# A change to a kernel

A Trainium2 kernel in raw Bass. Each change is traced through the code before it is run; then its result is given, and at the end why.

## The inputs

From the reference program:

~~~python
D_MODEL = 1024
BATCH = 1
SEQ = 1024
DEPTH = 2
DEC_BATCH = 8
DEC_SEQ = 4
PAST_LEN = 1024
PAGE_SIZE = 128
N_SELF = DEPTH // 2
MLSTM_HEADS = 8
MLSTM_DK = D_MODEL // 16
MLSTM_DV = D_MODEL // 8
MLSTM_CHUNK = 128
SB_HEADS = 16
SB_HEAD_DIM = D_MODEL // SB_HEADS
SB_BLOCK = 128
SB_BIAS_INIT = -6.0
D_FF = 4 * D_MODEL
EPS = 1e-6
kernel_name = 'yoco_mlstm_stickbreak_step'
_drawn_inputs = setup_inputs
def setup_inputs(seed: int = 0) -> dict:
    key = jax.random.key(seed)
    ks = jax.random.split(key, 24)
    f32 = jnp.float32
    n_pages = PAST_LEN // PAGE_SIZE
    n_used = DEC_BATCH * n_pages
    n_phys = n_used + (n_used + 3) // 4
    n_cross = DEPTH - N_SELF
    in_a = 2 * MLSTM_HEADS * MLSTM_DK + 2 * MLSTM_HEADS * MLSTM_DV + 2 * MLSTM_HEADS
    sbw = SB_HEADS * SB_HEAD_DIM
    def nrm(k, shape, scale=1.0):
        return jax.random.normal(k, shape, f32) * scale
    def gain(k, shape):
        return 1.0 + 0.02 * jax.random.normal(k, shape, f32)
    page_table = jax.random.permutation(ks[7], n_phys)[:n_used].reshape(DEC_BATCH, n_pages).astype(jnp.int32)
    return {
        'x_prompt': nrm(ks[0], (BATCH, SEQ, D_MODEL)),
        'x_sample': nrm(ks[1], (DEC_BATCH, DEC_SEQ, D_MODEL)),
        'state_c': nrm(ks[2], (N_SELF, DEC_BATCH, MLSTM_HEADS, MLSTM_DK, MLSTM_DV), 0.1),
        'state_n': nrm(ks[3], (N_SELF, DEC_BATCH, MLSTM_HEADS, MLSTM_DK), 0.1),
        'state_m': nrm(ks[4], (N_SELF, DEC_BATCH, MLSTM_HEADS)),
        'cache_k': nrm(ks[5], (n_phys, PAGE_SIZE, SB_HEADS, SB_HEAD_DIM)),
        'cache_v': nrm(ks[6], (n_phys, PAGE_SIZE, SB_HEADS, SB_HEAD_DIM)),
        'page_table': page_table,
        'norm_mix': gain(ks[8], (DEPTH, D_MODEL)),
        'norm_mlp': gain(ks[9], (DEPTH, D_MODEL)),
        'w_in_a': nrm(ks[10], (N_SELF, D_MODEL, in_a), D_MODEL ** -0.5),
        'b_i': nrm(ks[11], (N_SELF, MLSTM_HEADS), 0.1),
        'b_f': 3.0 + 3.0 * jax.random.uniform(ks[12], (N_SELF, MLSTM_HEADS), f32),
        'head_norm_a': gain(ks[13], (N_SELF, MLSTM_HEADS, MLSTM_DV)),
        'w_out_a': nrm(ks[14], (N_SELF, MLSTM_HEADS * MLSTM_DV, D_MODEL), (MLSTM_HEADS * MLSTM_DV) ** -0.5),
        'norm_kv': gain(ks[15], (D_MODEL,)),
        'w_kv': nrm(ks[16], (D_MODEL, 2 * sbw), D_MODEL ** -0.5),
        'w_q_b': nrm(ks[17], (n_cross, D_MODEL, sbw), D_MODEL ** -0.5),
        'w_out_b': nrm(ks[18], (n_cross, sbw, D_MODEL), sbw ** -0.5),
        'sb_bias': SB_BIAS_INIT + 0.5 * jax.random.normal(ks[22], (n_cross, SB_HEADS), f32),
        'w_up': nrm(ks[19], (DEPTH, D_MODEL, D_FF), D_MODEL ** -0.5),
        'w_down': nrm(ks[20], (DEPTH, D_FF, D_MODEL), D_FF ** -0.5),
        'norm_final': gain(ks[21], (D_MODEL,)),
    }
def setup_inputs(seed=0):
    import zlib
    import numpy as np
    out = dict(_drawn_inputs(seed))
    spreads = {}
    factors = {'head_norm_a': 5.031,
     'norm_kv': 8.189,
     'norm_final': 7.521,
     'cache_k': 3.092,
     'norm_mlp': 3.968}
    for name, (base, spread) in spreads.items():
        noise = np.random.default_rng([zlib.crc32(name.encode()), seed]).standard_normal(out[name].shape)
        drawn = base * np.exp(spread * noise) if base else spread * noise
        out[name] = __import__('jax').numpy.asarray(drawn.astype(out[name].dtype))
    for name, factor in factors.items():
        out[name] = (out[name] * factor).astype(out[name].dtype)
    return out
~~~

## The kernel

This version passes the check below. Parts that the changes do not touch are left out, as marked.

~~~python
from contextlib import ExitStack
import concourse.bass as bass
from concourse import mybir
ALU = mybir.AluOpType
ACT = mybir.ActivationFunctionType
AX = mybir.AxisListType
F32 = mybir.dt.float32
F32R = mybir.dt.float32r
BF16 = mybir.dt.bfloat16
I32 = mybir.dt.int32
P = 128
D = 1024
KT = D // P
SEQ = 1024
SB, ST = 8, 4
NS = SB * ST
T = SEQ + NS
NT = 3
TW = T // NT
NC = SEQ // P
NB = NC + 1
HA, DK, DV = 8, 64, 128
HB, DH = 16, 64
DFF = 4096
EPS = 1e-6
PAGE, NPG = 128, 8
# ... lines 27 to 32 left out
def f32(ap):
    return ap.bitcast(F32)
# ... lines 35 to 39 left out
    def sem(self, name):
        self.sems.append(self.nc.alloc_semaphore(name=f"p{self.number}_{name}"))
        return self.sems[-1]
# ... lines 43 to 46 left out
        self.eng, self.sem, self.n, self.base = eng, sem, 0, 0
# ... lines 48 to 58 left out
    w.loaded = [sem("w_loaded0"), sem("w_loaded1")]
    w.hi, w.split, w.gained, w.pool_passed = sem("w_hi_ready"), sem("w_split"), sem("w_gained"), sem("w_pool_passed")
    w.tile_ready, w.tile_free = sem("tile_ready"), [sem(f"tile_free{t}") for t in range(NT)]
    return w
def weight_turns(eng, stages, panel):
    n = tiles = before = 0
    for turns, panels in stages:
        per, per_tiles = len(panels), sum(x[1] for x in panels)
        assert per % 2 == 0 or (turns == 1 and panels is stages[-1][1])
        def turn(i, last, n0=n, t0=tiles, panels=panels, per=per, per_tiles=per_tiles):
# ... lines 69 to 74 left out
        before = panels[-1][1]
# ... lines 76 to 78 left out
        n, tiles = n + per * turns, tiles + per_tiles * turns
# ... lines 80 to 94 left out
def split_panel(pool, m, w, n, slot, gain):
    pool.sem_inc(w.pool_passed, 1)
    if gain is not None:
        wv = m.wraw[slot][:, :].rearrange("p (k j) -> p k j", k=KT)
        pool.tensor_tensor(wv, wv, gain[:, :].unsqueeze(2).broadcast_to([P, KT, P]), ALU.mult).then_inc(w.gained, 1)
        pool.wait_ge(w.gained, n + 1)
        pool.sem_inc(w.pool_passed, 1)
    pool.tensor_copy(m.whi[slot][:, :], m.wraw[slot][:, :]).then_inc(w.hi, 1)
    pool.wait_ge(w.hi, n + 1)
    pool.tensor_tensor(m.wlo[slot][:, :], m.wraw[slot][:, :], f32(m.whi[slot][:, :]), ALU.subtract)\
        .then_inc(w.split, 1)
def weight_splits(pool, m, w, stages):
    def panel(i, n, in_slot, slot, tiles, src, gain=None):
# ... lines 108 to 115 left out
def head_loads(sp, m, head, w=None, panels=0):
    for slot, (ap, _) in enumerate(head.panels):
        if w is not None:
            sp.wait_ge(w.split, panels - (panels + slot + 1) % 2)
        load_panel(sp, m, head.w, slot, ap)
def head_splits(pool, m, head, w=None, tiles=(0, 0)):
    for slot, (_, gain) in enumerate(head.panels):
        pool.wait_ge(head.w.loaded[slot], 16)
        if w is not None:
            pool.wait_ge(w.tile_ready, tiles[slot])
        split_panel(pool, m, head.w, slot, slot, gain)
def dense_tile(pe, whi, wlo, nk, off, xhi, xlo, t, bank):
    width = 1024 // nk
    last = None
    for k in range(nk):
        wh, wl = whi[:, k * width + off:k * width + off + P], wlo[:, k * width + off:k * width + off + P]
        xh, xl = xhi[:, k, t * TW:(t + 1) * TW], xlo[:, k, t * TW:(t + 1) * TW]
        pe.matmul(bank[:, 0:TW], wh, xh, start=(k == 0), stop=False)
        pe.matmul(bank[:, 0:TW], wh, xl, start=False, stop=False)
        last = pe.matmul(bank[:, 0:TW], wl, xh, start=False, stop=(k == nk - 1))
    return last
def dense_panel(pe, m, w, n, slot, before, x_ready=None):
    pe.wait_ge(w.split, n + 1)
    for t in range(NT):
        if x_ready is not None:
            x_ready(t)
        pe.wait_ge(w.tile_free[t], before)
        dense_tile(pe, m.whi[slot], m.wlo[slot], KT, 0, m.xhi, m.xlo, t, m.bank[t]).then_inc(w.tile_ready, 1)
def dense_first(pe, m, w, n, slot, before, x, between=None, at=KT // 2, bank0=0):
    pe.wait_ge(w.split, n + 1)
    for t in range(NT):
        if before:
            pe.wait_ge(w.tile_free[t], before)
    for k in range(KT):
# ... lines 150 to 152 left out
        for t in range(NT):
            wh, wl = m.whi[slot][:, k * P:(k + 1) * P], m.wlo[slot][:, k * P:(k + 1) * P]
            xh, xl = m.xhi[:, k, t * TW:(t + 1) * TW], m.xlo[:, k, t * TW:(t + 1) * TW]
            pe.matmul(m.bank[bank0 + t][:, 0:TW], wh, xh, start=(k == 0), stop=False)
            pe.matmul(m.bank[bank0 + t][:, 0:TW], wh, xl, start=False, stop=False)
# ... lines 158 to 163 stand in the diff
    s.sum, s.ln, s.rs = sem("sum_of_squares"), sem("rms_ln"), sem("rms_ready")
    return s
def norm_act_hi(act, m, s, h, gain):
    for k in range(KT):
        act.activation(m.xhi[:, k, :], h[:, k, :], ACT.Copy, scale=1.0 if gain is None else gain[:, k:k + 1])\
            .then_inc(s.hi, 1)
# ... lines 170 to 173 left out
def norm_act(act, m, s, h, gain):
    norm_act_hi(act, m, s, h, gain)
    for k in range(KT):
        norm_square(act, m, s, h, k)
def norm_dve_lo(dve, m, s, h, gain):
    for k in range(KT):
        dve.wait_ge(s.hi, k + 1)
        dve.scalar_tensor_tensor(out=m.xlo[:, k, :], in0=h[:, k, :], scalar=1.0 if gain is None else gain[:, k:k + 1],
                                 in1=f32(m.xhi[:, k, :]), op0=ALU.mult, op1=ALU.subtract).then_inc(s.x, 1)
def norm_add(dve, m, s, k):
# ... lines 184 to 186 left out
    else:
        dve.wait_ge(s.acc, k)
        dve.tensor_tensor(m.acc[:, :], m.acc[:, :], m.sq[k % 2][:, :], ALU.add).then_inc(s.acc, 1)
# ... lines 190 to 193 left out
def norm_pe(pe, m, s, bank0=3):
    pe.wait_ge(s.acc, KT)
    for t in range(NT):
        pe.matmul(m.bank[bank0 + t][:, 0:TW], m.ones[:, :], m.acc[:, t * TW:(t + 1) * TW], start=True, stop=True)\
            .then_inc(s.sum, 1)
def norm_act_rs(act, m, s, bank0=3):
    for t in range(NT):
        act.wait_ge(s.sum, t + 1)
# ... lines 202 to 205 left out
def start(nc, m, own):
    AT_DVE = 3
    TO = [3, 6, NB]
    with ExitStack() as c:
# ... lines 210 to 243 left out
        def _(pool):
# ... lines 245 to 264 left out
            def split(slot):
# ... lines 266 to 281 left out
        def _(pe):
# ... lines 283 to 293 left out
            def gates(t):
                pe.wait_ge(w.split, 1)
                for k in range(KT):
                    pe.wait_ge(s.x, t * KT + k + 1)
                    wh, wl = m.whi[0][:, k * P:(k + 1) * P], m.wlo[0][:, k * P:(k + 1) * P]
                    xh, xl = m.xhi[:, k, t * TW:(t + 1) * TW], m.xlo[:, k, t * TW:(t + 1) * TW]
# ... lines 300 to 325 left out
        def _(act):
# ... lines 327 to 332 left out
            def high(t):
                ts = slice(t * TW, (t + 1) * TW)
# ... lines 335 to 339 left out
            def square(t):
                ts = slice(t * TW, (t + 1) * TW)
# ... lines 342 to 354 left out
        def _(dve):
# ... lines 356 to 359 left out
            def low(t):
                ts = slice(t * TW, (t + 1) * TW)
# ... lines 362 to 365 left out
            def add(t):
                dve.wait_ge(s.sq, t + 1)
                q, ts = squares[t].rearrange("p (k t) -> p k t", k=KT), slice(t * TW, (t + 1) * TW)
# ... lines 369 to 386 left out
def final(nc, m, own):
    SLOTS = 3
    with ExitStack() as c:
        rows = [own.tensor(f"y_rows{i}", [P, D]) for i in range(SLOTS)]
        gain = own.tensor("gain_rows", [P, D])
# ... lines 392 to 455 left out
def mixer_a(nc, m, own):
    HP = HA // 2
    GROUPS = [(0, 4), (4, 4), (8, 1)]
    DA = DV + 1
# ... lines 460 to 496 left out
    TURNS = [x for items in PLANS for x, _ in items if x[0] in ("k", "v", "out")]
    TURN_NO = {x: i for i, x in enumerate(TURNS)}
# ... lines 499 to 507 left out
    with ExitStack() as c:
# ... lines 509 to 540 left out
        turned, turn_read, turn_read_dve = own.sem("turned"), own.sem("turn_read"), own.sem("turn_read_dve")
# ... lines 542 to 555 left out
        TILES = sum(x[1] for x in panels)
# ... lines 557 to 602 left out
        def _(pe):
            def third(tau, part):
# ... lines 605 to 611 left out
                for kk in range(*THIRDS[part]):
                    wh, wl = m.whi[n % 2][:, kk * P:(kk + 1) * P], m.wlo[n % 2][:, kk * P:(kk + 1) * P]
                    xh, xl = m.xhi[:, kk, t * TW:(t + 1) * TW], m.xlo[:, kk, t * TW:(t + 1) * TW]
# ... lines 615 to 640 left out
            def spread(x):
# ... lines 642 to 645 left out
                if j < 2:
                    head = 2 * p + h2
# ... lines 648 to 650 left out
                else:
                    for h2 in range(2):
                        head, z = 2 * p + h2, m.bank[2][0:NS, h2 * NS:(h2 + 1) * NS]
# ... lines 654 to 673 left out
            def state_adds(p, x):
# ... lines 675 to 679 left out
                for i, cb in enumerate(range(*TRIO_P[x])):
                    for h2 in range(2):
                        last = pe.matmul(m.bank[7][hr(h2), i * DA:(i + 1) * DA], kw[:, cb, h2, :], vtok[:, cb, h2, :], start=True, stop=True,
                                         skip_group_check=True)
                last.then_inc(dc_ready, 1)
            def state_adds_sample(p, x):
# ... lines 686 to 690 left out
                for i, b in enumerate(range(*TRIO_S[x])):
                    for h2 in range(2):
                        last = pe.matmul(m.bank[2][hr(h2), i * DA:(i + 1) * DA], kws[:, h2, b, :], vtok[0:NS, NC, h2, :], start=True, stop=True,
                                         skip_group_check=True)
# ... lines 695 to 757 left out
        def _(act):
# ... lines 759 to 766 left out
            for r in (0, 32, 64):
                rows_, heads = slice(r, r + HA), m.identb[r:r + HA, r:r + HA]
# ... lines 769 to 897 left out
        def _(dve):
            step = Pipe(dve, chain)
            def read_out(tau):
                (p, panel), t = PANELS[(tau - TAU0) // NT], (tau - TAU0) % NT
                ts = slice(t * TW, (t + 1) * TW)
# ... lines 903 to 922 left out
            for t in range(NT):
                ts = slice(t * TW, (t + 1) * TW)
# ... lines 925 to 929 left out
            for t in range(NT):
                ts = slice(t * TW, (t + 1) * TW)
# ... lines 932 to 989 left out
            def weigh_queries(p, x):
                ts = slice(x * TW, (x + 1) * TW)
# ... lines 992 to 1010 left out
            def weigh_scores(p, j):
                dve.wait_ge(s_ready, 3 * p + j + 1)
                dve.wait_ge(kw_ready, 4 * p + 4)
                n, ts = (P, slice(512 * j, 512 * j + 512)) if j < 2 else (NS, slice(SEQ, T))
# ... lines 1015 to 1018 left out
            def add_states(p, x):
# ... lines 1020 to 1023 left out
                for i, cb in enumerate(range(*TRIO_P[x])):
                    add = m.bank[7][:, i * DA:(i + 1) * DA]
# ... lines 1026 to 1089 left out
def mixer_b(nc, m, own):
    PAIRS = HB // 2
    GROUPS = [(0, 4), (4, 4), (8, 1)]
    SLOTS, RING = NC, 8
    PB, PAGES = 8, 2
    HALF = NPG // 2
    TILE_AT = [7, 6, 5, 4, 3, 2, 1, 0]
    CHUNKS = [[(512, (t + 1) * P), (0, 512)] if t >= 4 else [(0, (t + 1) * P)] for t in TILE_AT]
    CHUNK0 = [sum(len(x) for x in CHUNKS[:n]) for n in range(SLOTS + 1)]
    PACKS = [[(c, min(2, t + 1 - 2 * c)) for c in range(t // 2, -1, -1)] for t in TILE_AT]
    PACK0 = [sum(len(x) for x in PACKS[:n]) for n in range(SLOTS + 1)]
# ... lines 1101 to 1105 left out
    WEIGHTS_AT, STORES_AT = {0: 4, 1: 5, 4: 6}, {2: "values", 6: "keys"}
    THIRDS_AT = [4, 2, 2, 2, 4, 4, 4, 5]
    THIRDS = [(0, 3), (3, 6), (6, 8)]
# ... lines 1109 to 1114 stand in the diff
            p, n = s // SLOTS - back, s % SLOTS + back * SLOTS
            if 0 <= p < PAIRS and n in table:
                out.append((p, table[n]))
        return out
    def turns_of(s):
        p, n = divmod(s, SLOTS)
        rows = [(kind, q, y) for q, kind in at(ROWS_AT, s) for y in range(3)]
        rows += [("new", q, g) for q, g in at(NEW_AT, s)]
        pages = [("page", p, (g, half, j)) for p, (g, half) in at(KEYS_AT, s) for j in range(SG)]
        last = s - PACK_AFTER
        packs = []
        if 0 <= last < SLOTS * PAIRS:
            p, n = divmod(last, SLOTS)
            packs = [("pack", p, (n, c)) for c in range(len(PACKS[n]))]
        sat = [("sat", p, (g, x)) for p, g in at(SAT_AT, s) for x in range(3)]
        out = []
# ... lines 1131 to 1136 stand in the diff
        sb = own.tensor
        q, k = [sb(f"q{i}", [P, T]) for i in range(2)], [sb(f"k{i}", [P, T]) for i in range(2)]
        vst = sb("v_next", [P, T])
# ... lines 1140 to 1148 left out
        ys = sb("y_sample_rows", [P, P])
        bias, nbias = sb("bias", [P, HB]), sb("minus_bias", [P, HB])
# ... lines 1151 to 1156 stand in the diff
        z_ready, gates_ready, scanned, a_ready = own.sem("z_ready"), own.sem("gates_ready"), own.sem("scanned"), own.sem("weights_ready")
        pv_ready, y_ok = own.sem("pv_ready"), own.sem("y_tile")
        page_in, v_used = [own.sem(f"pages_in{i}") for i in range(PB)], own.sem("value_pages_used")
        qd_ready, zs_done, gates_s = own.sem("q_sample_ready"), own.sem("zs_by_seq"), own.sem("gates_s_ready")
        scanned_s, as_ready = own.sem("scanned_s"), own.sem("weights_s_ready")
        pvs_done, ys_read, ys_ok = own.sem("pvs_by_seq"), own.sem("ys_rows_ready"), own.sem("ys_tile")
# ... lines 1163 to 1165 left out
        for pp in range(PAIRS):
# ... lines 1167 to 1192 left out
        def unit_no(p, n, x, h2):
            return 2 * (p * CHUNK0[SLOTS] + CHUNK0[n] + x) + h2
# ... lines 1195 to 1200 left out
        def _(eng):
            with nc.allow_non_contiguous_dma(reason="a row's bias, 8 KB"):
                eng.dma_start(bias[:, :], m.d["sb_bias"][0:1, :].broadcast_to([P, HB])).then_inc(landed, 16)
                for h2 in range(2):
                    src = m.d["sb_bias"][0].rearrange("(q h) -> h q", h=2)[h2:h2 + 1, :]
                    eng.dma_start(sbias[h2::2, :], src.broadcast_to([P // 2, PAIRS])).then_inc(landed, 16)
            def weights(n):
                if n >= 2:
                    eng.wait_ge(w.split, n - 1)
                eng.dma_start(m.wraw[n % 2][:, :].rearrange("p (k j) -> p k j", j=P), panels[n][0](0))\
                    .then_inc(w.loaded[n % 2], 16)
            for n in range(2, 4):
                weights(n)
            def load_page(l):
                p, kind, g, quarter, j = load_of(l)
                if l >= PB:
                    pu, was, gu, qu, ju = load_of(l - PB)
                    if was == "keys":
                        eng.wait_ge(turned, TURN_NO["page", pu, (gu, qu // 2, ju)] + 1)
                    else:
                        eng.wait_ge(v_used, (pu * 2 + gu) * QUARTERS + qu + 1)
# ... lines 1222 to 1224 left out
                eng.dma_start(pages[l % PB][:, :, :], src[:, part:part + PAGES, :]).then_inc(page_in[l % PB], 16)
# ... lines 1226 to 1228 left out
                loads += 1
            for slot in range(EARLY, LAST):
# ... lines 1231 to 1236 stand in the diff
                        load_page(loads)
                        loads += 1
                for p, kind in at(STORES_AT, slot):
                    rows, prompt, sample, stored = (vrow[p % 2], vp_d, vs_d, stored_v) if kind == "values" else (krow, kp_d, ks_d, stored_k)
                    eng.wait_ge(turn_read, TURN_NO[kind, p, 2] + 1)
                    if p:
# ... lines 1243 to 1249 stand in the diff
        @block.gpsimd
        def _(pool):
            pool.memset(qd[:, :, :], 0.0).then_inc(filled, 1)
            for n in range(2, len(panels)):
                pool.wait_ge(w.loaded[n % 2], (n // 2 + 1) * 16)
                pool.wait_ge(w.tile_ready, (n - 1) * NT)
# ... lines 1256 to 1262 stand in the diff
                tile, part = divmod(d, len(THIRDS))
                tau = (p + 1) * TILES + tile
                n, t = tau // NT, tau % NT
                bank = m.bank[tau % 2]
                if part == 0:
                    pe.wait_ge(w.split, n + 1)
                    pe.wait_ge(w.tile_free[0], tau - 1)
                for kk in range(*THIRDS[part]):
                    wh, wl = m.whi[n % 2][:, kk * P:(kk + 1) * P], m.wlo[n % 2][:, kk * P:(kk + 1) * P]
                    xh, xl = m.xhi[:, kk, t * TW:(t + 1) * TW], m.xlo[:, kk, t * TW:(t + 1) * TW]
                    pe.matmul(bank[:, 0:TW], wh, xh, start=(kk == 0), stop=False)
                    pe.matmul(bank[:, 0:TW], wh, xl, start=False, stop=False)
                    last = pe.matmul(bank[:, 0:TW], wl, xh, start=False, stop=(kk == KT - 1))
                if part == len(THIRDS) - 1:
                    last.then_inc(w.tile_ready, 1)
            def z(p, n, x):
                c0, c1 = CHUNKS[n][x]
                tile, u = TILE_AT[n], unit_no(p, n, x, 0)
                if n == 0 and x == 0:
                    pe.wait_ge(w.tile_free[0], p * TILES + 2 * NT)
# ... lines 1283 to 1292 left out
            def turn(x):
                no = TURN_NO[x]
                if no >= 2:
                    pe.wait_ge(turn_read, no - 1)
# ... lines 1297 to 1314 left out
                elif kind == "new":
                    pe.wait_ge(w.tile_free[0], p * TILES + 2 * NT)
                    pe.wait_ge(qd_ready, p * 2 + 2)
                    for j in range(SG):
                        pe.matmul(bank[quad(j), 0:NS], qd[:, SG * e + j, :], k[p % 2][:, SEQ:T], start=True, stop=False,
                                  skip_group_check=True)
                    last = pe.matmul(bank[:, 0:NS], m.identb[:, :], m.new_mask[:, e, :], start=False, stop=True,
                                     skip_group_check=True)
# ... lines 1323 to 1345 left out
            def follow(y):
                kind, p, e = y
                if kind == "page" and e[2] == SG - 1:
# ... lines 1349 to 1357 left out
                    for j in range(SG):
                        last = pe.matmul(m.bank[2][quad(j), :], qd[:, SG * g + j, :], kpT[j][:, :], start=True, stop=True,
                                         skip_group_check=True)
                    last.then_inc(zs_done, 1)
                elif kind == "pack":
# ... lines 1363 to 1365 left out
                    pe.wait_ge(turn_read, TURN_NO[y] + 1)
                    if x == 0 and (p or n):
                        pe.wait_ge(y_ok, p * SLOTS + n)
# ... lines 1369 to 1375 left out
            def values(p, g, quarter):
                if quarter == 0:
                    pe.wait_ge(turn_read, TURN_NO["sat", p, (g, 2)] + 1)
# ... lines 1379 to 1382 left out
                for i in range(PAGES):
                    for j in range(SG):
                        l = load_no(p, "values", g, quarter, j)
                        last = pe.matmul(m.bank[2][quad(j), 0:P], asT[:, quarter * PAGES + i, quad(j)], pages[l % PB][:, i, :],
                                         start=(quarter == 0 and i == 0), stop=False, skip_group_check=True)
                last.then_inc(v_used, 1)
                if quarter == QUARTERS - 1:
                    for j in range(SG):
                        last = pe.matmul(m.bank[2][quad(j), 0:P], asT[0:NS, NC, quad(j)], vrow[p % 2][0:NS, NC, :], start=False,
                                         stop=True, skip_group_check=True)
                    last.then_inc(pvs_done, 1)
            pending = []
# ... lines 1395 to 1402 stand in the diff
                if tiles:
                    z(p, n, 0)
                settle(0)
                for i, y in enumerate(turns_of(slot)):
                    turn(y)
                    settle(1)
                    pending.append(y)
# ... lines 1410 to 1415 stand in the diff
                        if x < len(quarters):
                            values(*quarters[x])
                    if i == LAST_AFTER:
                        for q, g in at(LAST_VALUES_AT, slot):
                            values(q, g, QUARTERS - 1)
                while fill:
                    third(p, d)
                    d, fill = d + 1, fill - 1
                settle(1 if 0 <= slot < SLOTS * PAIRS - 1 else 0)
                if len(turns_of(slot)) < 2 and lower:
                    z(p, n, 1)
                assert len(turns_of(slot)) > LAST_AFTER or not at(LAST_VALUES_AT, slot)
                placed = sum(len(x) for i, x in VALUES_AFTER.items() if i < len(turns_of(slot)))
                for y in quarters[placed:]:
                    values(*y)
            for e in range(NT, TILES):
                pe.wait_ge(w.split, e // NT + 1)
                if e >= NT + 2:
                    pe.wait_ge(w.tile_free[0], e - 1)
                slot = (e // NT) % 2
                dense_tile(pe, m.whi[slot], m.wlo[slot], KT, 0, m.xhi, m.xlo, e % NT, m.bank[e % 2])\
                    .then_inc(w.tile_ready, 1)
# ... lines 1438 to 1440 left out
            for slot in range(LAST):
# ... lines 1442 to 1444 left out
        def _(act):
            def gates(p, n, x, h2):
                c0, c1 = CHUNKS[n][x]
                act.wait_ge(z_ready, p * CHUNK0[SLOTS] + CHUNK0[n] + x + 1)
                u, head = unit_no(p, n, x, h2), 2 * p + h2
                if u >= RING:
                    pu, nu, xu, _ = UNITS[u - RING]
                    upper = len(CHUNKS[nu]) > 1 and xu == 0
                    act.wait_ge(turned, TURN_NO["pack", pu, (nu, len(PACKS[nu]) - (3 if upper else 1))] + 1)
                if x == 0 and u >= 2:
                    act.wait_ge(a_ready, u - 1)
                zb, skip = m.bank[3 + h2], int(c0 == 0)
                act.activation(a[u % RING][:, 0:c1 - c0], zb[:, 0:c1 - c0], ACT.Sigmoid, bias=bias[:, head:head + 1])
                act.activation(sticks[h2][:, c0 + skip - 1:c1 - 1], zb[:, skip:c1 - c0], ACT.Sigmoid,
                               bias=nbias[:, head:head + 1], scale=-1.0).then_inc(gates_ready, 1)
# ... lines 1460 to 1523 left out
            for slot in range(EARLY, LAST):
                p, n = divmod(slot, SLOTS)
                turns = turns_of(slot)
                tiles = 0 <= p < PAIRS
# ... lines 1528 to 1549 left out
        def _(dve):
            dve.wait_ge(spilled, 16 * KT)
            dve.wait_ge(s.rs, 1)
            def read_out(tau, bank):
                p, e = divmod(tau, TILES)
                j, t = divmod(e, NT)
                ts = slice(t * TW, (t + 1) * TW)
# ... lines 1557 to 1573 left out
            def chain_of(p, n, x):
                c0, c1 = CHUNKS[n][x]
                u = unit_no(p, n, x, 0)
                lo, hi = max(c0 - 1, 0), c1 - 1
# ... lines 1578 to 1598 left out
            def run_out(p, n):
                tile = TILE_AT[n]
                dve.wait_ge(pv_ready, p * PACK0[SLOTS] + PACK0[n + 1])
                dve.tensor_copy(m.h[:, p, tile * P:(tile + 1) * P], m.bank[7][:, 0:P]).then_inc(y_ok, 1)
# ... lines 1603 to 1612 left out
            for slot in range(LAST + 1):
# ... lines 1614 to 1620 left out
                if p < PAIRS - 1:
                    d = sum(THIRDS_AT[:n])
                    done = [(p + 1) * TILES + x // len(THIRDS) for x in range(d, d + THIRDS_AT[n]) if x % len(THIRDS) == len(THIRDS) - 1]
                if p < PAIRS:
# ... lines 1625 to 1627 left out
                if p < PAIRS and len(CHUNKS[n]) > 1:
                    chain_of(p, n, 1)
                for tau in done[1:]:
                    read_out(tau, m.bank[tau % 2])
                for pc, g in at(LATER_AT, slot):
                    chain_sample(pc, g, 0)
# ... lines 1634 to 1640 stand in the diff
        uhi = own.tensor("u_hi", [P, UT, T], F32R)
        ulo = own.tensor("u_lo", [P, UT, T], F32R)
        relu = [own.tensor(f"relu{t}", [P, TW], F32) for t in range(NT)]
        sqr = [own.tensor(f"relu_sq{t}", [P, TW], F32) for t in range(NT)]
        w, s = head.w, norm_sems(own.sem)
        y_hi, y_x = own.sem("y_hi_ready"), own.sem("y_split")
# ... lines 1647 to 1649 left out
        out_v = w_out.rearrange("(k p) (m j) -> m p k j", p=P, j=P)
        up_v = w_up.rearrange("(k p) (c u j) -> u c p k j", p=P, j=P, u=UT)
        down_v = w_down.rearrange("(c k p) (q j) -> q c p k j", k=UT, p=P, j=2 * P)
        QD = D // (2 * P)
        stages = [(KT // 2, [(lambda i, s_=s_: out_v[i * 2 + s_], NT) for s_ in range(2)]),
                  (CH, [(lambda i, u=u: up_v[u, i], NT) for u in range(UT)]
                   + [(lambda i, q=q: down_v[q, i], 2 * NT) for q in range(QD)])]
# ... lines 1657 to 1664 stand in the diff
            def behind(i, j):
                gather_page(nc, sp, m, i * (UT + QD) + j, m.d["cache_v"], m.v_pages, gathered)
            weight_loads(sp, m, w, stages, behind if gather else None)
            if after is not None:
                head_loads(sp, m, after, w, KT + CH * (UT + QD))
                for k in range(KT):
                    for t in range(NT):
                        sp.wait_ge(w.tile_free[t], USES_OUT + (CH - 1) * USES_C + UT + k + 1)
                    sp.dma_start(m.spill[k], m.h[:, k, :]).then_inc(after.spilled, 16)
            if gather:
                sp.wait_ge(gathered, 16 * SB * NPG)
        @block.gpsimd
        def _(pool):
            weight_splits(pool, m, w, stages)
            if after is not None:
                head_splits(pool, m, after, w, (TILES_OUT + CH * TILES_C - 2 * NT, TILES_OUT + CH * TILES_C))
        @block.tensor
        def _(pe):
# ... lines 1683 to 1699 stand in the diff
                    for k in range(KT):
                        last = out_matmuls(n, k, t)
                    last.then_inc(w.tile_ready, 1)
            dense_first(pe, m, w, KT, 0, USES_OUT, s.x, between=lambda: norm_pe(pe, m, s))
            def turn(i, first):
                for u in range(first, UT):
                    dense_panel(pe, m, w, i * (UT + QD) + (KT + u), u % 2, i * USES_C + (USES_OUT + u))
                for q in range(QD):
                    pe.wait_ge(w.split, i * (UT + QD) + (KT + UT + q + 1))
                    for mm in range(2):
                        for t in range(NT):
                            pe.wait_ge(w.tile_free[t], i * USES_C + (USES_OUT + UT + 2 * q + mm))
                            if q == 0 and mm == 0:
                                pe.wait_ge(u_ready, i * (UT * NT) + ((UT - 1) * NT + t + 1))
                            dense_tile(pe, m.whi[q % 2], m.wlo[q % 2], UT, mm * P, uhi, ulo, t, m.bank[t])\
                                .then_inc(w.tile_ready, 1)
            turn(0, 1)
            with pe.Fori(1, CH - norm_after) as i:
                turn(i, 0)
            if norm_after:
                turn(CH - 1, 0)
                def sums():
                    pe.wait_ge(w.tile_free[2], USES_OUT + CH * USES_C)
                    norm_pe(pe, m, after.s, 2)
                dense_first(pe, m, after.w, 0, 0, 0, after.s.x, between=sums, at=KT - 2, bank0=5)
        @block.scalar
        def _(act):
            def x_high(k):
                if k >= HALF:
# ... lines 1729 to 1738 stand in the diff
                    x_high(HALF)
                for t in range(NT):
                    act.wait_ge(w.tile_free[t], k + 1)
                norm_square(act, m, s, m.h, k)
                if k < HALF:
                    x_high(k)
            for k in range(HALF + 1, KT):
# ... lines 1746 to 1750 left out
            def turn(i):
                for u in range(UT):
                    for t in range(NT):
                        n = u * NT + t
                        toks = slice(t * TW, (t + 1) * TW)
                        act.wait_ge(w.tile_free[t], i * USES_C + (USES_OUT + u + 1))
                        act.activation(uhi[:, u, toks], relu[t][:, :], ACT.Square)
                        act.activation(sqr[t][:, :], relu[t][:, :], ACT.Square).then_inc(sq_ready, 1)
            with act.Fori(0, CH - norm_after) as i:
                turn(i)
            if norm_after:
                turn(CH - 1)
                for k in range(KT):
                    for t in range(NT):
                        act.wait_ge(w.tile_free[t], USES_OUT + (CH - 1) * USES_C + UT + k + 1)
                    act.activation(m.xhi[:, k, :], m.h[:, k, :], ACT.Copy).then_inc(after.s.hi, 1)
                    norm_square(act, m, after.s, m.h, k)
                norm_act_rs(act, m, after.s, 2)
        @block.vector
        def _(dve):
            def x_low(k):
                dve.wait_ge(s.hi, k + 1)
                for t in range(NT):
# ... lines 1774 to 1788 stand in the diff
                norm_add(dve, m, s, k)
                if k < HALF:
                    x_low(k)
            for k in range(HALF + 1, KT):
                x_low(k)
            dve.wait_ge(s.rs, 1)
            def turn(i, ending):
                for u in range(UT):
                    for t in range(NT):
                        n, toks = u * NT + t, slice(t * TW, (t + 1) * TW)
                        dve.wait_ge(w.tile_ready, i * TILES_C + (TILES_OUT + n + 1))
                        dve.scalar_tensor_tensor(out=relu[t][:, :], in0=m.bank[t][:, 0:TW], scalar=0.0, in1=m.rs[:, toks],
                                                 op0=ALU.max, op1=ALU.mult).then_inc(w.tile_free[t], 1)
                        dve.wait_ge(sq_ready, i * (UT * NT) + (n + 1))
                        dve.tensor_tensor(ulo[:, u, toks], sqr[t][:, :], f32(uhi[:, u, toks]), ALU.subtract)\
                            .then_inc(u_ready, 1)
                for k in range(KT):
                    for t in range(NT):
                        dve.wait_ge(w.tile_ready, i * TILES_C + (TILES_OUT + UT * NT + k * NT + t + 1))
                        ht = m.h[:, k, t * TW:(t + 1) * TW]
                        dve.tensor_tensor(ht, m.bank[t][:, 0:TW], ht, ALU.add).then_inc(w.tile_free[t], 1)
                    if ending:
                        dve.wait_ge(after.s.hi, k + 1)
                        dve.tensor_tensor(m.xlo[:, k, :], m.h[:, k, :], f32(m.xhi[:, k, :]), ALU.subtract).then_inc(after.s.x, 1)
# ... lines 1813 to 1825 left out
def program(nc, d):
    with ExitStack() as c:
# ... lines 1828 to 1832 left out
        m.xhi, m.xlo = sb("x_hi", [P, KT, T], F32R), sb("x_lo", [P, KT, T], F32R)
        m.wraw = [sb(f"w_raw{i}", [P, D]) for i in range(2)]
        m.whi = [sb(f"w_hi{i}", [P, D], F32R) for i in range(2)]
        m.wlo = [sb(f"w_lo{i}", [P, D], F32R) for i in range(2)]
# ... lines 1837 to 1848 left out
        m.g_mlp = [sb(f"g_mlp{l}", [P, KT]) for l in range(2)]
        m.g_kv = sb("g_kv", [P, KT])
        m.bank = [c.enter_context(nc.psum_tensor(f"bank{i}", [P, 512], F32)) for i in range(8)]
        m.spill = nc.dram_tensor("h_spill", [KT, P, T], F32, kind="Internal").ap()
        used, done = [0], []
        def phase(f, *args):
            used[0] += 1
            with ExitStack() as stack:
                own = Own(nc, stack, used[0])
                f(nc, m, own, *args)
                done.extend(own.sems)
# ... lines 1860 to 1866 left out
        out_panels = [[(slices(x[0], i), None) for i in range(2)] for x in (d["w_out_a"], d["w_out_b"])]
        first_panels = [[(last128, None), (slices(d["w_in_a"][0][:, 0:3072], 8), None)], out_panels[0],
                        [(slices(d["w_q_b"][0], 0), m.g_mix[1]), (slices(d["w_kv"], 0), m.g_kv)], out_panels[1]]
        owners = [Own(nc, c, f"w{i}") for i in range(4)]
        m.heads = [Head(own, panels) for own, panels in zip(owners, first_panels)]
# ... lines 1872 to 1883 stand in the diff
    import concourse.bacc as _bacc
    from concourse.bass_utils import run_bass_kernel_spmd as _run
    nc = _bacc.Bacc("TRN2", target_bir_lowering=False, num_devices=1, dynamic_dma_scratch_size=1024)
# ... lines 1887 to 1896 left out
~~~

## The check

Each version is built for the chip and then run in the instruction-level simulator with its race detector on. The run must end, and the outputs must be finite and agree with the reference within bounds. A version can fail by a data race, a semaphore race, a deadlock, NaN or inf, wrong values, a read of memory that it has not written, or a refusal by the build. The simulator fills memory that was never written with NaN and refuses most reads of bytes that still belong to an earlier tile.

## Change 1, to the kernel above

~~~diff
--- before.py
+++ after.py
@@ -158,6 +158,10 @@
             last = pe.matmul(m.bank[bank0 + t][:, 0:TW], wl, xh, start=False, stop=(k == KT - 1))
             if k == KT - 1:
                 last.then_inc(w.tile_ready, 1)
+def early_place(k):
+    return (k + KT // 2) % KT
+def first_bank(m, t):
+    return m.bank[t][:, 0:TW] if t < 2 else m.bank[7][:, P:P + TW]
 def norm_sems(sem):
     s = Fields()
     s.hi, s.x, s.sq, s.acc = sem("x_hi_ready"), sem("x_ready"), sem("square_ready"), sem("squares_added")
@@ -1109,6 +1113,7 @@
     TILES = 3 * NT
     assert sum(THIRDS_AT) == TILES * len(THIRDS)
     EARLY, LAST = -2, SLOTS * PAIRS + 1
+    OUT_FROM, OUT_K = SLOTS * (PAIRS - 1) + 5, PAIRS - 1
     def at(table, s, default=None):
         out = []
         for back in (-1, 0, 1):
@@ -1131,6 +1136,7 @@
         for i in range(max(len(pages), len(packs))):
             out += pages[i:i + 1] + packs[i:i + 1]
         return rows + out + sat + [("ys", p, g) for p, g in at(YS_AT, s)]
+    OUT_SKIP = sum(len(turns_of(s)) for s in range(OUT_FROM, LAST)) - OUT_K
     TURNS = [x for s in range(EARLY, LAST) for x in turns_of(s)]
     TURN_NO = {x: i for i, x in enumerate(TURNS)}
     with ExitStack() as c:
@@ -1151,6 +1157,8 @@
         sbias, nsbias = sb("bias_sample", [P, PAIRS]), sb("minus_bias_sample", [P, PAIRS])
         w, s = m.heads[2].w, m.heads[2].s
         spilled = m.heads[2].spilled
+        after = m.heads[3]
+        y_hi, y_x = own.sem("y_hi_ready"), own.sem("y_split")
         landed, filled, chain = own.sem("b_landed"), own.sem("fills"), own.sem("dve_step")
         turned, turn_read = own.sem("turned"), own.sem("turn_read")
         stored_v, stored_k = own.sem("v_rows_stored"), own.sem("k_rows_stored")
@@ -1231,6 +1239,8 @@
                 for p, n in at(WEIGHTS_AT, slot):
                     if 3 * p + n < len(panels):
                         weights(3 * p + n)
+                if slot == OUT_FROM - 2:
+                    head_loads(eng, m, after, w, 3 * PAIRS)
                 used = len(at(KEYS_AT, slot)) * 2 * SG + len(at(VALUES_AT, slot)) * SG * QUARTERS
                 for _ in range(used):
                     if loads < PAIRS * LOADS:
@@ -1243,7 +1253,6 @@
                         eng.wait_ge(stored, 32 * p)
                     eng.dma_start(prompt[p], rows[:, 0:NC, :]).then_inc(stored, 16)
                     eng.dma_start(sample[p], rows[0:NS, NC, :]).then_inc(stored, 16)
-            head_loads(eng, m, m.heads[3], w, 3 * PAIRS)
             eng.wait_ge(stored_v, 32 * PAIRS)
             eng.wait_ge(stored_k, 32 * PAIRS)
             eng.wait_ge(spilled, 16 * KT)
@@ -1256,7 +1265,24 @@
                 if n % 3 == 1:
                     pool.wait_ge(a_ready, unit_no(n // 3 - 1, 2, 0, 0))
                 split_panel(pool, m, w, n, n % 2, panels[n][2])
-            head_splits(pool, m, m.heads[3], w, (TILES * PAIRS - NT, TILES * PAIRS))
+            def split_out(slot):
+                pool.wait_ge(after.w.loaded[slot], 16)
+                split_panel(pool, m, after.w, slot, slot, None)
+            def split_y(k):
+                hi, lo = m.xhi[:, early_place(k), :], m.xlo[:, early_place(k), :]
+                pool.wait_ge(y_ok, (k + 1) * SLOTS)
+                pool.wait_ge(turn_read, TURN_NO["ys", k, 1] + 1)
+                pool.tensor_copy(hi, m.h[:, k, :]).then_inc(y_hi, 1)
+                pool.wait_ge(y_hi, k + 1)
+                pool.tensor_tensor(lo, m.h[:, k, :], f32(hi), ALU.subtract).then_inc(y_x, 1)
+            pool.wait_ge(w.tile_ready, TILES * PAIRS)
+            pool.wait_ge(a_ready, unit_no(PAIRS - 1, 3, 0, 0))
+            split_out(0)
+            for k in range(4):
+                split_y(k)
+            split_out(1)
+            for k in range(4, OUT_K):
+                split_y(k)
         @block.tensor
         def _(pe):
             def third(p, d):
@@ -1395,8 +1421,21 @@
             def settle(left):
                 while len(pending) > left:
                     follow(pending.pop(0))
+            def out_first(k):
+                pe.wait_ge(y_x, k + 1)
+                if k == 0:
+                    pe.wait_ge(after.w.split, 1)
+                    pe.wait_ge(w.tile_free[0], TILES * PAIRS)
+                wh, wl = m.whi[0][:, k * P:(k + 1) * P], m.wlo[0][:, k * P:(k + 1) * P]
+                for t in range(NT):
+                    bank, ts = first_bank(m, t), slice(t * TW, (t + 1) * TW)
+                    xh, xl = m.xhi[:, early_place(k), ts], m.xlo[:, early_place(k), ts]
+                    pe.matmul(bank, wh, xh, start=(k == 0), stop=False, skip_group_check=True)
+                    pe.matmul(bank, wh, xl, start=False, stop=False, skip_group_check=True)
+                    pe.matmul(bank, wl, xh, start=False, stop=False, skip_group_check=True)
             def turns(slot, fill, d):
                 p, n = divmod(slot, SLOTS)
+                outs = sum(len(turns_of(x)) for x in range(OUT_FROM, slot)) - OUT_SKIP
                 quarters = [(q, g, x) for q, g in at(VALUES_AT, slot) for x in range(QUARTERS - 1)]
                 tiles = 0 <= p < PAIRS
                 lower = tiles and len(CHUNKS[n]) > 1
@@ -1410,6 +1449,8 @@
                     if fill:
                         third(p, d)
                         d, fill = d + 1, fill - 1
+                    if slot >= OUT_FROM and outs + i >= 0:
+                        out_first(outs + i)
                     if i == 1 and lower:
                         z(p, n, 1)
                     for x in VALUES_AFTER.get(i, ()):
@@ -1634,7 +1675,7 @@
                 for pq, _ in at(QUERIES_AT, slot):
                     if pq:
                         sample_queries(pq)
-def out_and_mlp(nc, m, own, w_out, w_up, w_down, gain, gather, head, after, norm_after):
+def out_and_mlp(nc, m, own, w_out, w_up, w_down, gain, gather, head, after, norm_after, begun):
     with ExitStack() as c:
         UT = 4
         CH = DFF // (UT * P)
@@ -1657,8 +1698,18 @@
         TILES_OUT, TILES_C = KT * NT, UT * NT + QD * 2 * NT
         USES_OUT, USES_C = KT, UT + QD * 2
         HALF = KT // 2
-        yhi = [uhi[:, k, :] for k in range(HALF)] + [m.xhi[:, k, :] for k in range(HALF, KT)]
-        ylo = [ulo[:, k, :] for k in range(HALF)] + [m.xlo[:, k, :] for k in range(HALF, KT)]
+        if begun:
+            yhi = [m.xhi[:, early_place(k), :] for k in range(HALF)] + [uhi[:, k - HALF, :] for k in range(HALF, KT)]
+            ylo = [m.xlo[:, early_place(k), :] for k in range(HALF)] + [ulo[:, k - HALF, :] for k in range(HALF, KT)]
+            y_order = [KT - 1] + list(range(HALF, KT - 1))
+        else:
+            yhi = [uhi[:, k, :] for k in range(HALF)] + [m.xhi[:, k, :] for k in range(HALF, KT)]
+            ylo = [ulo[:, k, :] for k in range(HALF)] + [m.xlo[:, k, :] for k in range(HALF, KT)]
+            y_order = list(range(KT))
+        def out_bank(n, t):
+            if begun and n < 2:
+                return m.bank[3 + t][:, 0:TW] if n else first_bank(m, t)
+            return m.bank[t][:, 0:TW]
         block = c.enter_context(nc.Block())
         @block.sync
         def _(sp):
@@ -1683,17 +1734,32 @@
             def out_matmuls(n, k, t):
                 slot, ts = n % 2, slice(t * TW, (t + 1) * TW)
                 wh, wl = m.whi[slot][:, k * P:(k + 1) * P], m.wlo[slot][:, k * P:(k + 1) * P]
-                pe.matmul(m.bank[t][:, 0:TW], wh, yhi[k][:, ts], start=(k == 0), stop=False)
-                pe.matmul(m.bank[t][:, 0:TW], wh, ylo[k][:, ts], start=False, stop=False)
-                return pe.matmul(m.bank[t][:, 0:TW], wl, yhi[k][:, ts], start=False, stop=(k == KT - 1))
-            pe.wait_ge(w.split, 1)
-            for k in range(KT):
-                pe.wait_ge(y_x, k + 1)
+                check = dict(skip_group_check=True) if begun and n == 0 else {}
+                pe.matmul(out_bank(n, t), wh, yhi[k][:, ts], start=(k == 0), stop=False, **check)
+                pe.matmul(out_bank(n, t), wh, ylo[k][:, ts], start=False, stop=False, **check)
+                return pe.matmul(out_bank(n, t), wl, yhi[k][:, ts], start=False, stop=(k == KT - 1), **check)
+            if begun:
+                pe.wait_ge(w.split, 2)
+                for k in range(HALF):
+                    for t in range(NT):
+                        out_matmuls(1, k, t)
+                pe.wait_ge(y_x, 1)
                 for t in range(NT):
-                    last = out_matmuls(0, k, t)
-                    if k == KT - 1:
-                        last.then_inc(w.tile_ready, 1)
-            for n in range(1, KT):
+                    out_matmuls(0, KT - 1, t).then_inc(w.tile_ready, 1)
+                pe.wait_ge(y_x, KT - HALF)
+                for t in range(NT):
+                    for k in range(HALF, KT):
+                        last = out_matmuls(1, k, t)
+                    last.then_inc(w.tile_ready, 1)
+            else:
+                pe.wait_ge(w.split, 1)
+                for k in range(KT):
+                    pe.wait_ge(y_x, k + 1)
+                    for t in range(NT):
+                        last = out_matmuls(0, k, t)
+                        if k == KT - 1:
+                            last.then_inc(w.tile_ready, 1)
+            for n in range(2 if begun else 1, KT):
                 pe.wait_ge(w.split, n + 1)
                 for t in range(NT):
                     pe.wait_ge(w.tile_free[t], n)
@@ -1729,10 +1795,11 @@
                     act.wait_ge(w.tile_ready, TILES_OUT)
                 act.activation(m.xhi[:, k, :], m.h[:, k, :], ACT.Copy, scale=gain[:, k:k + 1]).then_inc(s.hi, 1)
             act.preload_act_table_set("natural_log_exp_and_others")
-            for k in range(KT):
+            for k in y_order:
                 act.activation(yhi[k], m.h[:, k, :], ACT.Copy).then_inc(y_hi, 1)
             for k in range(KT):
-                act.wait_ge(y_x, k + 1)
+                if k in y_order:
+                    act.wait_ge(y_x, max(y_order.index(x) for x in y_order if x <= k) + 1 if begun else k + 1)
                 act.dma_start(m.h[:, k, :], m.spill[k]).then_inc(h_back[k], 16)
             for k in range(KT):
                 if k == KT - 1:
@@ -1774,15 +1841,15 @@
                     dve.wait_ge(w.tile_free[t], k + 1)
                 dve.scalar_tensor_tensor(out=m.xlo[:, k, :], in0=m.h[:, k, :], scalar=gain[:, k:k + 1],
                                          in1=f32(m.xhi[:, k, :]), op0=ALU.mult, op1=ALU.subtract).then_inc(s.x, 1)
-            for k in range(KT):
-                dve.wait_ge(y_hi, k + 1)
+            for i, k in enumerate(y_order):
+                dve.wait_ge(y_hi, i + 1)
                 dve.tensor_tensor(ylo[k], m.h[:, k, :], f32(yhi[k]), ALU.subtract).then_inc(y_x, 1)
             for k in range(KT):
                 dve.wait_ge(h_back[k], 16)
                 for t in range(NT):
                     dve.wait_ge(w.tile_ready, k * NT + t + 1)
                     ht = m.h[:, k, t * TW:(t + 1) * TW]
-                    dve.tensor_tensor(ht, m.bank[t][:, 0:TW], ht, ALU.add).then_inc(w.tile_free[t], 1)
+                    dve.tensor_tensor(ht, out_bank(k, t), ht, ALU.add).then_inc(w.tile_free[t], 1)
                 if k == KT - 1:
                     dve.wait_ge(w.tile_ready, TILES_OUT)
                     x_low(HALF)
@@ -1872,12 +1939,12 @@
         m.outputs = []
         phase(start)
         phase(mixer_a)
-        phase(out_and_mlp, d["w_out_a"][0], d["w_up"][0], d["w_down"][0], m.g_mlp[0], True, m.heads[1], m.heads[2], 1)
+        phase(out_and_mlp, d["w_out_a"][0], d["w_up"][0], d["w_down"][0], m.g_mlp[0], True, m.heads[1], m.heads[2], 1, False)
         done.extend(owners[0].sems + owners[1].sems)
         nc.clear_and_free_semaphores(done)
         nc.all_engine_barrier()
         phase(mixer_b)
-        phase(out_and_mlp, d["w_out_b"][0], d["w_up"][1], d["w_down"][1], m.g_mlp[1], False, m.heads[3], None, 0)
+        phase(out_and_mlp, d["w_out_b"][0], d["w_up"][1], d["w_down"][1], m.g_mlp[1], False, m.heads[3], None, 0, True)
         phase(final)
 def kernel(**inputs):
     import numpy as _np
~~~

### Trace

1. Hunks in order.
- Helpers: `early_place(k)` = (k+4)%8; `first_bank` gives `bank[0]`, `bank[1]` columns 0:352, and `bank[7]` columns 128:480 for t = 2.
- `OUT_FROM` = 61, `OUT_K` = 7; `OUT_SKIP`; `after = m.heads[3]`; semaphores `y_hi`, `y_x` in `mixer_b`.
- DMA queue: `head_loads` moves from the end to slot 59.
- Pool: `head_splits` replaced by `split_out` and `split_y` (writes `whi/wlo`, `xhi/xlo`; reads `m.h`).
- PE: `out_first(k)` accumulates output panel 0 in banks 0, 1, 7, called inside `turns`.
- `out_and_mlp`: flag `begun`, new `yhi/ylo`, `y_order` = [7, 4, 5, 6], `out_bank` (panel 1 in banks 3 to 5), reordered PE, ACT and DVE loops.
- `program` passes False, then True.

2. When does `out_first` run? PAIRS = 8, SLOTS = 8, LAST = 65. With S turns in slots 61 to 64, `OUT_SKIP` = S − 7, and `outs + i` is the turn's index from slot 61 minus (S − 7). So k = 0..6 fall on the last seven turns. How many fall in each slot depends on `turns_of`, whose tables are left out.

3. Are packs among those seven turns? A pack of tile slot n is turned in slot 56 + n + `PACK_AFTER`; that constant is left out. `TILE_AT` = [7..0], so n = 5 is tile 2 with 2 packs, n = 6 tile 1 with 1 pack, n = 7 tile 0 with 1 pack. With LAST one past the 64 slots, `PACK_AFTER` is at most 1 if the packs of n = 7 are to be turned. With 1, slot 64 holds the n = 7 pack first among its turns (rows precede, none for pair 8), then any `sat` and `ys` turns. So the position of the last pack relative to `out_first(0)` depends on whether slot 64 has seven turns after it. `LAST_VALUES_AT` and `YS_AT` are left out; a slot seems to hold one group's three `sat` turns or one `ys` turn, which makes seven later turns unlikely. `OUT_FROM` at slot 61 and the choice of columns 128:480, beside the 0:128 used for tiles, both fit overlap.

4. Who else uses bank 7? DVE: `dve.tensor_copy(m.h[:, p, tile * P:(tile + 1) * P], m.bank[7][:, 0:P]).then_inc(y_ok, 1)` after `wait_ge(pv_ready, p * PACK0[SLOTS] + PACK0[n + 1])`. So the pack's follow-up matmuls write `bank[7][:, 0:P]`. The PE waits `y_ok >= p * SLOTS + n` only before the first pack of the next tile. Two questions follow: the written-bits, and concurrent access.

5. Written-bits. The Trainium skill, PSUM — Partial Sum Buffer, states that a matmul with `first_mm` clears the bits of the whole bank on the quadrants it writes, so two open groups in one bank and quadrant cannot both use it. `out_first(0)` issues `start=True` on `bank[7][:, 128:480]` over 128 partitions. If a later tile's first pack matmul has `start=True`, the partial sum of t = 2 is overwritten at the next k, giving wrong values. Conversely, `out_first(0)` between two packs of one tile would break that tile's sum. The pack matmul lines (1369 to 1375) are left out and their flags are not in the diff, so the diff did not alter them.

6. Concurrent access. `out_first(k)` waits on `y_x >= k+1`, `after.w.split >= 1` and `w.tile_free[0] >= 72`. `y_x` at k = 6 follows a wait for `y_ok >= 56`: pair 6 is copied out, the last tile of pair 7 is not covered. Take the last tile, p = 7, n = 7: the PE increments `pv_ready`, DVE starts its read of `bank[7][:, 0:128]`, and the PE goes on. `turn(y)`, `settle(1)` runs the follow of the pack one turn later, immediately followed in that loop trip by `out_first(outs + i)`, which writes `bank[7][:, 128:480]` without a wait on `y_ok >= 64`. If that pack is earlier than the last seven turns, `out_first(0)` still has no printed wait that orders it after DVE's copy. The same skill page states that a TensorE write and a VectorE read of one bank and quadrant collide even on disjoint columns. Only an indirect order through left-out waits could close this, and only if every pack precedes `out_first(0)`. On the printed lines the pair is unordered.

7. Banks 0 and 1. The last `third` tiles are tau = 70, 71; `w.tile_free[0] >= 72` covers DVE's `read_out` of both. For p = 7 no thirds run (`p < PAIRS - 1` on DVE). The banks used by `turn` are left out. This wait closes the printed uses.

8. Pool's writes to `xhi/xlo`. The last PE readers are the thirds, each tile ending in `w.tile_ready`; `pool.wait_ge(w.tile_ready, TILES * PAIRS)` = 72 precedes every `split_y` and both `split_out`. Places written: k = 0..6 → 4, 5, 6, 7, 0, 1, 2. All operands are SBUF, legal for GpSimd. The copy and subtract are separated by `wait_ge(y_hi, k + 1)`.

9. Pool's read of `m.h[:, k, :]`. Prompt columns: `y_ok >= (k+1)*8`. Sample columns: `turn_read >= TURN_NO["ys", k, 1] + 1`; which engine writes those columns (there is a `ys_ok` semaphore) is left out, so this stays undecided.

10. Weights. At slot 59 `head_loads` waits `w.split >= 23` for slot 0 and `>= 24` for slot 1; 24 panels exist, all loaded by slot 52 (`WEIGHTS_AT` {4: 6} at p = 5 is panel 21, p = 6 gives 22, 23 at slots 48, 49). No cycle: those splits need earlier `a_ready` only. `split_panel(..., n=slot)` waits `hi >= slot+1` in order 0, 1.

11. Deadlock on the PE? `out_first(k)` needs `y_x`, which needs `a_ready` for pair 7 slot 3 (slot 59), `y_ok >= 56` and the `ys` turn of pair 6, all before slot 61 if `at` places it at most one pair late and early in it. No cycle is shown.

12. `out_and_mlp` with `begun`. Panel 1, k = 0..3 reads `xhi[:, 4..7]`, written by `split_y(0..3)`. k = 7 uses `uhi[:, 3]`, first in `y_order`, guarded by `y_x >= 1`; k = 4..6 by `y_x >= 4`. `tile_ready` counts 1–3 for panel 0, 4–6 for panel 1, matching `k * NT + t + 1`. Panel 2 writes `bank[t]` after `tile_free[t] >= 2`. ACT's reload of `m.h[:, k]`: k = 4 waits 2, k = 6 waits 4, k = 7 waits 4; k < 4 has no reader left in this phase. `x_high(k<4)` writes `xhi[:, 0..3]`, no longer read; k ≥ 4 waits `TILES_OUT`. Banks 3 to 5 are reused by `norm_pe` after `s.acc` = 8, which follows DVE's reads. These counts agree.

13. Weighing. The counts and SBUF accesses close. Bank 7 is shared: the PE writes it in `out_first` with no printed order against DVE's `run_out` read, which would be met in `mixer_b`, before any output comparison. Cleared written-bits giving wrong values come second and depend on left-out flags. A bank conflict on bank 7 is the forecast.

Verdict before the run: it fails with a data race (chance of passing: 30 in 100).

### Result

The version failed with a data race.

~~~text
PsumBankConflict: PSUM bank conflict (core 0): PE WRITE(bank7) and the earlier DVE READ(bank7) both use PSUM bank 7, partitions 0-31, and nothing orders them: the earlier instruction is DVE instruction #1376 and engine PE is only synchronized with DVE instructions through #1375.
Prior Instruction I-20798 : DVE TensorCopy wait:S[p4_pv_ready]>=154 out=[dt.float32@h_set+7904:[[8448, 128], [1, 128]]] in=[dt.float32@bank7_set:[[512, 128], [1, 128]]]  update:S[p4_y_tile]++1
Current Instruction I-17280 :  PE Matmult out=[dt.float32@bank7_set+128:[[512, 128], [1, 352]]] in=[dt.float32r@x_hi_set+4928:[[8448, 128], [1, 352]], dt.float32r@w_hi0_set:[[1024, 128], [1, 128]]] start_tensor_calc=True stop_tensor_calc=False tile_size=(128, 128) tile_position=(0, 0) 
~~~

## Trying a fix

Step 6 found it. `x_hi_set+4928` is place 4, t = 2: `out_first(0)`. `p4_pv_ready` >= 154 = 7 * 20 + 14 is `run_out(7, 3)`, earlier than step 6's tile. Later packs still use bank 7, so its third waits for `y_ok` = 64, which also covers step 5.

~~~diff
--- before.py
+++ after.py
@@ -1422,4 +1422,11 @@
                 while len(pending) > left:
                     follow(pending.pop(0))
+            def out_part(k, t):
+                wh, wl = m.whi[0][:, k * P:(k + 1) * P], m.wlo[0][:, k * P:(k + 1) * P]
+                bank, ts = first_bank(m, t), slice(t * TW, (t + 1) * TW)
+                xh, xl = m.xhi[:, early_place(k), ts], m.xlo[:, early_place(k), ts]
+                pe.matmul(bank, wh, xh, start=(k == 0), stop=False, skip_group_check=True)
+                pe.matmul(bank, wh, xl, start=False, stop=False, skip_group_check=True)
+                pe.matmul(bank, wl, xh, start=False, stop=False, skip_group_check=True)
             def out_first(k):
                 pe.wait_ge(y_x, k + 1)
@@ -1427,11 +1434,6 @@
                     pe.wait_ge(after.w.split, 1)
                     pe.wait_ge(w.tile_free[0], TILES * PAIRS)
-                wh, wl = m.whi[0][:, k * P:(k + 1) * P], m.wlo[0][:, k * P:(k + 1) * P]
-                for t in range(NT):
-                    bank, ts = first_bank(m, t), slice(t * TW, (t + 1) * TW)
-                    xh, xl = m.xhi[:, early_place(k), ts], m.xlo[:, early_place(k), ts]
-                    pe.matmul(bank, wh, xh, start=(k == 0), stop=False, skip_group_check=True)
-                    pe.matmul(bank, wh, xl, start=False, stop=False, skip_group_check=True)
-                    pe.matmul(bank, wl, xh, start=False, stop=False, skip_group_check=True)
+                for t in range(NT - 1):
+                    out_part(k, t)
             def turns(slot, fill, d):
                 p, n = divmod(slot, SLOTS)
@@ -1470,4 +1472,8 @@
                 for y in quarters[placed:]:
                     values(*y)
+                if slot == LAST - 1:
+                    pe.wait_ge(y_ok, SLOTS * PAIRS)
+                    for k in range(OUT_K):
+                        out_part(k, NT - 1)
             for e in range(NT, TILES):
                 pe.wait_ge(w.split, e // NT + 1)
~~~

Bank 7 now takes the output panel only after `settle(0)` has issued the last pack and DVE has copied all 64 tiles, so neither a conflict nor a cleared written-bit remains there. `y_x` has already reached 7 through `out_first(6)`. The new wait needs only `run_out(7, 7)`, so a deadlock is unlikely. The risk is a second fault hidden so far: the left-out banks of `turn`, or the sample columns that Pool reads from `m.h`. Chance of passing: 77 in 100.

The patched version passed the check.

The run confirms that `out_part` with t = 2 is ordered behind `run_out` and that the values hold; it was not run on a chip. It does not show whether the pack flags would have cleared the sum's bits. The patch cures the fault. It gives up the overlap of the third token tile's sums with the last slots' turns; the first two token tiles keep theirs. Whether another bank could hold these sums rests on left-out lines.

## Why change 1 failed

The rule comes from the Trainium skill, PSUM — Partial Sum Buffer: two engines that touch one bank and quadrant must be ordered, even on disjoint columns. Before the change, the pack matmuls were protected by `pe.wait_ge(y_ok, p * SLOTS + n)` ahead of each next tile's first pack, and no printed line of `mixer_b` wrote anything else in `bank[7]`.

On a chip, an overlap in time raises `PSUM_COLLISION` and corrupts the read.

The trace in hindsight. Steps 5 and 6 decided it: step 6 found the missing `y_ok` wait, step 5 the reason why a wait for one tile's copy might not be enough. Step 6 followed the last tile and `y_ok >= 64`, but the reported copy is that of n = 3. Its "one turn later" is also wrong: `settle(1)` comes before `pending.append(y)` and leaves one entry, so within a slot's loop a pack's follow runs two turns after its own turn, or in a `settle` outside the loop. The PE's wait of 60 before the first pack of n = 4 would have ordered that copy, so the packs of n = 4 to 7 come after `out_first(0)`. That settles step 3's doubt, which rested on left-out tables. Step 5's written-bits fault still depends on flags that are not printed, and no run tested it alone. Step 10's "earlier `a_ready` only" leaves out the printed waits of those splits on `w.loaded` and `w.tile_ready`, and step 13's "SBUF accesses close" claims more than step 9, which left the sample columns of `m.h` undecided. Step 11 reads the `a_ready` wait one slot too late: a count of `unit_no(PAIRS - 1, 3, 0, 0)` covers the units before that one, so it ends with those of slot 58. Steps 7, 9 and 11 rested on left-out lines; the patched version keeps those waits and meets the check.

To carry over. When a change places a new matmul output in spare columns of a PSUM bank that VectorE or ScalarE still reads, check that some chain of waits orders the new matmul against that read wherever they share a quadrant. Also check that no other group's `start=True` matmul falls in the same bank and quadrant while the new sum is open, and that the new sum's own `start=True` does not fall inside another open group there.
